# A change to a kernel

A Trainium2 kernel in raw Bass. Each change is traced through the code before it is run; then its result is given, and at the end why.

## The inputs

From the reference program:

~~~python
D_MODEL = 1024
BATCH = 1
SEQ = 256
DEPTH = 2
GRID_W = 64
CTX_LEN = 256
N_EVEN = (DEPTH + 1) // 2
N_ODD = DEPTH // 2
N_MOD = 6
NORM_EPS = 1e-6
ROPE_BASE = 10000.0
Q_BLOCK = 128
NEG_INF = -1e30
A_GROUPS = 4
A_GROUP_DIM = 128
A_WIDTH = A_GROUPS * A_GROUP_DIM
CHUNK = 128
B_HEADS = 4
B_HEAD_DIM = 64
B_WIDTH = B_HEADS * 2 * B_HEAD_DIM
EVEN_IN = 2 * A_WIDTH + 3 * B_WIDTH
C_HEADS = 8
C_HEAD_DIM = 64
C_WIDTH = C_HEADS * C_HEAD_DIM
WIN_H = 8
WIN_W = 16
D_HEADS = 4
D_NOPE = 64
D_ROPE = 32
D_VDIM = 128
Q_LORA = 256
KV_LORA = 128
D_WIDTH = D_HEADS * D_VDIM
ODD_IN = 3 * C_WIDTH + Q_LORA + KV_LORA + D_ROPE
MIX_WIDTH = A_WIDTH + B_WIDTH
D_FF = 2816
N_EXPERTS = 8
TOP_K = 2
D_FF_EXPERT = 3584
kernel_name = 'hybrid_diffusion_trunk'
~~~

The reference program's inputs, by name, type and shape:

~~~text
x: float32 [1, 256, 1024]
c: float32 [1, 1024]
ctx: float32 [1, 256, 1024]
c_ctx: float32 [1024]
w_mod: float32 [2, 1024, 6144]
b_mod: float32 [2, 6144]
norm_g: float32 [2, 4, 1024]
ev_w_in: float32 [1, 1024, 2560]
ev_w_out: float32 [1, 1024, 1024]
sgu_w: float32 [1, 4, 128, 128]
sgu_b: float32 [1, 4, 128]
sgu_g: float32 [1, 512]
diff_lq1: float32 [1, 64]
diff_lk1: float32 [1, 64]
diff_lq2: float32 [1, 64]
diff_lk2: float32 [1, 64]
diff_subln_g: float32 [1, 128]
ffn_w1: float32 [1, 1024, 2816]
ffn_w3: float32 [1, 1024, 2816]
ffn_w2: float32 [1, 2816, 1024]
od_w_in: float32 [1, 1024, 1952]
od_w_out: float32 [1, 1024, 1024]
na_rpb: float32 [1, 8, 15, 31]
mla_gq: float32 [1, 256]
mla_w_uq: float32 [1, 256, 384]
mla_gkv: float32 [1, 128]
mla_w_ukv: float32 [1, 128, 768]
router_w: float32 [1, 1024, 8]
moe_w1: float32 [1, 8, 1024, 3584]
moe_w3: float32 [1, 8, 1024, 3584]
moe_w2: float32 [1, 8, 3584, 1024]
~~~

## The kernel

This version passes the check below. Parts that the changes do not touch are left out, as marked.

~~~python
import math
import numpy as np
import concourse.bass as bass
from concourse import mybir
from contextlib import ExitStack
F32 = mybir.dt.float32
F32R = mybir.dt.float32r
I32 = mybir.dt.int32
U32 = mybir.dt.uint32
ALU = mybir.AluOpType
ACT = mybir.ActivationFunctionType
AX = mybir.AxisListType.X
P = 128
D = 1024
KT = D // P
CTX = 256
TOK = 512
SEQ = 256
TT = TOK // P
EPS = 1e-6
GRID = 64
WIN_W = 16
RPB_W = 31
ROWS = SEQ // GRID
REPEAT = GRID + 1
A_W = 512
EV_IN = 2560
OD_IN = 1952
FF = 2816
FT = FF // P
NE = 8
FFE = 3584
JE = FFE // 512
UNIT = 2048
NRAW = 6
NSPLIT = 2
NSP_E = 3
CAP = 128
LAM_INIT = 0.8 - 0.6 * math.exp(-0.3 * 0)
C_ID, C_ONE, C_R0, C_R1, C_TRI, C_IOTA, C_MASK, C_NEG = 0, 128, 256, 384, 480, 608, 736, 800
C_SEL = 864
C_ALL = 896
V_NG, V_C, V_GQ, V_GKV, V_SUB, V_SG, V_ALL = 0, 64, 80, 82, 83, 84, 88
# ... lines 44 to 64 left out
    def angles(dim):
        n = dim // 4
        inv = (1.0 / (np.float32(10000.0) ** (np.arange(n, dtype=np.float32) / np.float32(n)))).astype(np.float32)
        row, col = (t // GRID).astype(np.float32), (t % GRID).astype(np.float32)
        return np.concatenate([row[:, None] * inv, col[:, None] * inv], axis=-1).astype(np.float32)
# ... lines 70 to 77 left out
    def cols(m, c0, n=256):
        return [(0, (KT, n), m.rearrange("(k p) n -> p k n", p=P)[:, :, c0:c0 + n])]
    def mods(l, m0, m1):
        return [("split", f"mod{l}", cols(w["w_mod"][l], 256 * m)) for m in range(m0, m1)]
# ... lines 82 to 90 left out
    down = w["ffn_w2"][0].rearrange("(k p) n -> p k n", p=P)
    units += [("split", "down", [(0, (2, D), down[:, 2 * s:2 * s + 2, :])]) for s in range(FT // 2)]
    od = w["od_w_in"][0]
# ... lines 94 to 101 left out
NORMS = ["n0", "sub0", "sub1", "sub2", "sub3", "n1", "n2", "n3", "n4", "cq", "ckv", "n5", "n6", "n7"]
def expert_order():
    order = [("a", 0), ("b", 0)]
    for j in range(1, JE):
        order += [("a", j), ("b", j), ("d", j - 1)]
    return order + [("d", JE - 1)]
ORDER = expert_order()
NU = 2 * len(ORDER)
XBANK = (7, 2)
CBANK = (6, 7, 2, 3)
def trunk(nc, w, out):
    ctx = ExitStack()
    with ctx:
        def sb(name, shape, dt=F32):
            return ctx.enter_context(nc.sbuf_tensor(name, shape, dt))
        sems = {}
        def S(name):
            if name not in sems:
                sems[name] = ctx.enter_context(nc.semaphore(name))
            return sems[name]
        RAW = sb("raw_weights", [P, NRAW, UNIT])
        SPH = sb("split_high", [P, NSPLIT, UNIT], F32R)
        SPL = sb("split_low", [P, NSPLIT, UNIT], F32R)
        X = sb("residual", [P, KT, TOK])
        HH = sb("h_high", [P, KT, TOK], F32R)
        HL = sb("h_low", [P, KT, TOK], F32R)
        Y = sb("y", [P, KT, TOK])
        CON = sb("constants", [P, C_ALL])
        TAB = sb("angles", [P, 4, SEQ])
        IDR = sb("ident_r", [P, P], F32R)
        BM = sb("b_mod_cols", [P, 96])
        VC = sb("vector_cols", [P, V_ALL])
        SC = sb("silu_c", [P, KT, 2])
        SCR = sb("silu_c_halves", [P, 4 * KT + P], F32R)
        MROW = sb("mod_row_buffers", [36, 512])
        MT = sb("mod_tiles", [64, 2, P])
        MOD = sb("modulation", [P, 2, 48, 2])
        VEC = sb("affine", [P, 2, 4, KT, 2])
        SM = sb("small", [P, 64])
        OVS = ExitStack()
        OV = OVS.enter_context(nc.sbuf_tensor("overlay", [P, 12288], F32))
        OVS.close()
        MP = sb("expert_onehot", [P, 2, NE + 1, CAP], F32R)
        MPT = sb("expert_onehot_t", [P, NE + 1, SEQ], F32R)
        XEH, XEL = sb("xe_high", [P, KT, CAP], F32R), sb("xe_low", [P, KT, CAP], F32R)
        GTH, GTL = sb("gt_high", [P, 2, 512], F32R), sb("gt_low", [P, 2, 512], F32R)
        YEH, YEL = sb("ye_high", [P, D], F32R), sb("ye_low", [P, D], F32R)
        PS = [ctx.enter_context(nc.psum_tensor(f"bank{i}", [P, 512], F32)) for i in range(8)]
        ident, ones = CON[:, C_ID:C_ID + P], CON[:, C_ONE:C_ONE + P]
        tri = CON[:, C_TRI:C_TRI + P]
        def ov(a, n, *shape):
            v = OV[:, a:a + n]
            if len(shape) == 2:
                return v.rearrange("p (a b) -> p a b", a=shape[0])
            return v
        SQ, TMP, HF, RS = ov(0, 1024, 2, 512), ov(1024, 1024, 2, 512), ov(2048, 1024, 2, 512), ov(3072, 512)
        QK, V, U = ov(0, 4096, 8, 512), ov(4096, 2048, 4, 512), ov(6144, 2048, 4, 512)
        SV, OUN = ov(8192, 2048, 4, 512), ov(10240, 2048, 4, 512)
        WST, SBB = Y[:, 7, :], Y[:, 6, :]
        PB = Y[:, 0:4, :]
        PT = Y[:, 4:6, :]
        QC, KC, VCT = ov(0, 1024, 4, 256), ov(1024, 2048, 4, 512), ov(3072, 2048, 4, 512)
        CQ, CKV = ov(5120, 512, 2, 256), ov(5632, 512)
        KD, VD, QD = ov(6144, 2048, 4, 512), ov(8192, 2048, 4, 512), ov(10240, 1024, 4, 256)
        BT = ov(11264, 512, 2, 256)
        G = ov(0, FT * 512, FT, 512)
        HFULL = Y[:, :, 256:512]
        YACC = Y[:, :, 0:256]
        HTH = HH[:, 0:4, :].rearrange("p (t f) n -> p t (f n)", t=2)
        HTL = HL[:, 0:4, :].rearrange("p (t f) n -> p t (f n)", t=2)
        YG, GE, SIL = X[:, 0:4, 0:256], X[:, 4:6, 0:256], X[:, 6:8, 0:256]
        RT = ov(10752, 512)
        OUTT = ov(4096, 2048, 2, 1024)
        UNITS = weight_units(w)
        need, count = [], [0] * NRAW
        release, ns, nd = [], 0, 0
        split_at, direct_at = [], []
        of = {}
        full_after = []
        for r, (kind, stage, parts) in enumerate(UNITS):
            count[r % NRAW] += 16 * len(parts)
            need.append(count[r % NRAW])
            if kind == "split":
                of.setdefault(stage, []).append(ns)
                full_after.append((full_after[-1] if ns else 0)
                                  + (0 if stage == "down" else 1 if stage[:3] == "mod" else 2))
                ns += 1
                split_at.append(r)
                release.append(("split_low_done", ns))
            elif kind == "latent":
                latent_at = r
                release.append(("mla_full", 12))
            else:
                nd += 1
                direct_at.append(r)
                release.append(("direct_used", nd))
        stage_of = [UNITS[r][1] for r in split_at]
        def run(stage):
            s, last, out_, i = of[stage][0], of[stage][-1], [], 0
            while s <= last or (s < ns and stage_of[s][:3] == "mod"):
                mod = stage_of[s][:3] == "mod"
                out_.append((s, None if mod else i))
                i += not mod
                s += 1
            return out_
        mod_index = {s: i for i, s in enumerate(of["mod0"] + of["mod1"])}
        def raw_of(r):
            return RAW[:, r % NRAW, :]
        def esplit(u):
            g = u % NSP_E
            if g < NSPLIT:
                return SPH[:, g, :], SPL[:, g, :]
            return (HH[:, 4:8, :].rearrange("p a b -> p (a b)"), HL[:, 4:8, :].rearrange("p a b -> p (a b)"))
        def item_used(b, e, i):
            return S("e_slots"), e * NU + (b * NE * NU + NSP_E + 2 * i + 2)
        def halves(c0):
            return [(0, 0, 256), (1, 256, 512)] if c0 == 0 else [(1, 0, 256)]
        def norm(name, nt, src, width, dim, ready, scratch=(SQ, RS)):
            return dict(name=name, nt=nt, src=src, width=width, dim=dim, ready=ready, sq=scratch[0], rs=scratch[1])
        def xs(c0):
            return lambda t: X[:, t, c0:TOK]
        def ys(c0):
            return lambda t: Y[:, t, c0:TOK]
        N = {
# ... lines 226 to 245 left out
        def norm_root(name):
            return S("norm_root"), N[name]["index"] + 1
        def act_square(act, n, t):
            act.wait_ge(S(n["ready"][0]), n["ready"][1](t))
            if t >= 2:
                act.wait_ge(S("squares_used"), n["tiles_before"] + t - 1)
            act.activation(n["sq"][:, t % 2, :n["width"]], n["src"](t), ACT.Square).then_inc(S("squares"), 1)
        def act_squares(act, n):
            for t in range(n["nt"]):
                act_square(act, n, t)
        def act_root(act, n):
            act.wait_ge(S("squares_used"), n["tiles_before"] + n["nt"])
            act.activation(n["rs"][:, :n["width"]], PS[6][:, :n["width"]], ACT.Sqrt,
                           bias=SM[:, 0:1], scale=1.0 / n["dim"]).then_inc(S("norm_root"), 1)
        def pe_sum(pe, n, t):
            pe.wait_ge(S("squares"), n["tiles_before"] + t + 1)
            pe.matmul(PS[6][:, :n["width"]], ones, n["sq"][:, t % 2, :n["width"]],
                      start=(t == 0), stop=(t == n["nt"] - 1)).then_inc(S("squares_used"), 1)
        def pe_sums(pe, n):
            for t in range(n["nt"]):
                pe_sum(pe, n, t)
        own_steps = [0]
        def link(dve, ins):
            own_steps[0] += 1
            ins.then_inc(S("vector_step"), 1)
            dve.wait_ge(S("vector_step"), own_steps[0])
        def dve_rstd(dve, n):
            dve.wait_ge(*norm_root(n["name"]))
            r = n["rs"][:, :n["width"]]
            link(dve, dve.reciprocal(r, r))
        def mod_vectors(l, which):
            return VEC[:, l, 2 * which], MOD[:, l, 24 * which:24 * which + 8]
        def dve_modulate(dve, n, c0, full=False):
            nt, wd = n["nt"], n["width"]
            def tmp(t):
                if t >= 2:
                    dve.wait_ge(S(n["name"] + "_h"), t - 1)
                dve.tensor_tensor(TMP[:, t % 2, :wd], n["src"](t), RS[:, :wd], ALU.mult)\
                   .then_inc(S(n["name"] + "_tmp"), 1)
            tmp(0)
            tmp(1)
            for t in range(nt):
                if not full:
                    dve.wait_ge(S(n["name"] + "_hh"), t + 1)
                    dve.tensor_tensor(HL[:, t, c0:TOK], HF[:, t % 2, :wd], HH[:, t, c0:TOK].bitcast(F32),
                                      ALU.subtract).then_inc(S(n["name"] + "_hl"), 1)
                if t + 2 < nt:
                    tmp(t + 2)
        def act_modulate(act, n, l, which, c0, full=False):
# ... lines 295 to 311 left out
            def tmp(t):
                dve.tensor_tensor(TMP[:, t % 2, :wd], n["src"](t), RS[:, :wd], ALU.mult)\
                   .then_inc(S(n["name"] + "_tmp"), 1)
# ... lines 315 to 323 left out
                    last = dve.scalar_tensor_tensor(xt, TMP[:, t % 2, a0:a1], gg[:, t, v:v + 1], xt,
                                                    ALU.mult, ALU.add)
                last.then_inc(S(n["name"] + "_res"), 1)
        def act_split(act, s):
            r = split_at[s]
            act.wait_ge(S(f"raw{r % NRAW}"), need[r])
            if s >= NSPLIT:
                act.wait_ge(*unit_used(s - NSPLIT))
            act.activation(SPH[:, s % NSPLIT, :], raw_of(r), ACT.Copy).then_inc(S("split_high_done"), 1)
        def dve_split(dve, s):
            dve.wait_ge(S("split_high_done"), s + 1)
            dve.tensor_tensor(SPL[:, s % NSPLIT, :], raw_of(split_at[s]), SPH[:, s % NSPLIT, :].bitcast(F32),
                              ALU.subtract).then_inc(S("split_low_done"), 1)
        def upto(eng, one):
            at = [0]
            def to(s):
                while at[0] <= min(s, ns - 1):
                    one(eng, at[0])
                    at[0] += 1
            return to
        def three(pe, ps, wh, wl, xh, xl, first, last):
            pe.matmul(ps, wh, xh, start=first, stop=False)
            pe.matmul(ps, wh, xl, start=False, stop=False)
            return pe.matmul(ps, wl, xh, start=False, stop=last)
        def bank_full(s, j):
            return S("bank_full"), full_after[s] - 1 + j
        def unit_used(s):
            if s in of["down"]:
                return S("gk_used"), 2 * of["down"].index(s) + 2
            return S("bank_full"), full_after[s]
        def gemm_unit(pe, s, kind, c0, banks, free, hready=None, offs=(0, 128)):
            hi, lo = SPH[:, s % NSPLIT, :], SPL[:, s % NSPLIT, :]
            pe.wait_ge(S("split_low_done"), s + 1)
            for j in range(2):
                if free[j] is not None:
                    pe.wait_ge(*free[j])
                parts = 1 if kind == "f" else 2
                for q in range(parts):
                    for k in range(KT):
                        if hready is not None and j == 0 and q == 0:
                            pe.wait_ge(S(hready), k + 1)
                        if kind == "f":
                            a = slice(256 * k + offs[j], 256 * k + offs[j] + P)
                            m = three(pe, banks[j][:, :TOK - c0], hi[:, a], lo[:, a], HH[:, k, c0:TOK],
                                      HL[:, k, c0:TOK], k == 0, k == KT - 1)
                        else:
                            tt = 2 * j + q
                            a, b = slice(P * tt, P * tt + P), slice(256 * k, 256 * k + 256)
                            m = three(pe, banks[j][:, 256 * q:256 * q + 256], HH[:, k, a], HL[:, k, a],
                                      hi[:, b], lo[:, b], k == 0, k == KT - 1)
                if j == 0:
                    m.then_inc(S("bank_full"), 1)
            m.then_inc(S("bank_full"), 1)
        def pe_mod(pe, s):
            i = mod_index[s]
            if i % 2 == 0 and i >= 2:
                pe.wait_ge(S("mod_rows"), i // 2)
            pe.wait_ge(S("split_low_done"), s + 1)
            o = PS[7][:, 256 * (i % 2):256 * (i % 2) + 256]
            for k in range(KT):
                for half in (SPH, SPL):
                    last = pe.matmul(o, SCR[:, 4 * k:4 * k + P], half[:, s % NSPLIT, 256 * k:256 * k + 256],
                                     start=(k == 0 and half is SPH), stop=(k == KT - 1 and half is SPL))
            last.then_inc(S("bank_full"), 1)
        def act_mod(act, s):
            i = mod_index[s]
            if i % 2 == 0:
                return
            n = i // 2
            act.wait_ge(*unit_used(s))
            if n >= 6:
                act.wait_ge(S(f"mod_moved{n % 2}"), 64 * ((n - 4) // 2))
# ... lines 396 to 398 left out
            if n < 4:
                move_rows(act, n, f"first_moved{n % 2}")
        def move_rows(eng, n, moved):
            eng.wait_ge(S("mod_rows"), n + 1)
            if n >= 8 and n % 4 == 0:
                eng.wait_ge(S("mod_full"), n // 4 - 1)
            for r in range(4):
                eng.dma_start(MT[16 * r + 4 * (n % 4):16 * r + 4 * (n % 4) + 4, (n // 4) % 2, :],
                               MROW[32 * (n % 2) + r:32 * (n % 2) + r + 1, :].rearrange("r (m c) -> r m c", m=4))\
                    .then_inc(S(moved), 16)
        def pe_mod_third(pe, t):
            for b in range(2):
                if t == 0:
                    pe.wait_ge(S(f"first_moved{b}"), 64 * 2)
                else:
                    pe.wait_ge(S(f"mod_moved{b}"), 64 * 2 * t)
            pe.matmul(PS[6][:, 0:32], MT[0:64, t % 2, :], CON[0:64, C_SEL:C_SEL + 32],
                      start=True, stop=True).then_inc(S("mod_full"), 1)
        def dve_mod_third(dve, t):
            l, m0 = t // 3, 16 * (t % 3)
            dve.wait_ge(S("mod_full"), t + 1)
            dve.tensor_tensor(MOD[:, l, m0:m0 + 16, :], PS[6][:, 0:32].rearrange("p (m v) -> p m v", v=2),
                              BM[:, 48 * l + m0:48 * l + m0 + 16].rearrange("p (m o) -> p m o", o=1)
                              .to_broadcast([P, 16, 2]), ALU.add).then_inc(S("mod_evac"), 1)
            dve.wait_ge(S("mod_evac"), t + 1)
        def dve_affine(dve, l, which, plus_one, m):
            g = VC[:, V_NG + 8 * (4 * l + which):V_NG + 8 * (4 * l + which) + 8]\
                .rearrange("p (m o) -> p m o", o=1).to_broadcast([P, KT, 2])
            return dve.scalar_tensor_tensor(VEC[:, l, which], MOD[:, l, m:m + 8, :], plus_one, g, ALU.add, ALU.mult)
# ... lines 428 to 450 left out
        NB_ = len(att1) - 8
        def pe_attention(pe, a, units):
            def scores(i):
                u = units[i]
                if i >= 2:
                    pe.wait_ge(S(f"exp{a}"), i - 1)
                for m in range(len(u["q"])):
                    last = pe.matmul(PS[2 * (i % 2) + m][:, :P * u["nk"]], u["q"][m], u["k"][m],
                                     start=True, stop=True)
                last.then_inc(S(f"scores{a}"), 1)
# ... lines 461 to 564 left out
        def pe_sgu(pe, g):
            if g >= 2:
                pe.wait_ge(S("sgu_mixed"), g - 1)
            for t in range(TT):
                last = pe.matmul(PS[2 + g % 2][:, P * t:P * t + P], SV[:, t, P * g:P * g + P], WST[:, P * g:P * g + P],
                                 start=True, stop=True)
            last.then_inc(S("sgu_full"), 1)
        def dve_sgu(dve, g):
            t1 = Y[:, 4 + g % 2, :]
            dve.wait_ge(S("sgu_full"), g + 1)
            if g >= 2:
                dve.wait_ge(S("sgu_out"), g - 1)
            bias = SBB[:, P * g:P * g + P].rearrange("p (o n) -> p o n", o=1).to_broadcast([P, TT, P])
            dve.scalar_tensor_tensor(t1.rearrange("p (t n) -> p t n", t=TT),
                                     PS[2 + g % 2][:, :].rearrange("p (t n) -> p t n", t=TT),
                                     VC[:, V_SG + g:V_SG + g + 1], bias, ALU.mult, ALU.add)\
               .then_inc(S("sgu_mixed"), 1)
            dve.wait_ge(S("sgu_mixed"), g + 1)
            dve.tensor_tensor(U[:, g, :], t1, U[:, g, :], ALU.mult).then_inc(S("sgu_out"), 1)
        def ropes(l):
            if l == 0:
                return [(QK[:, t, CTX:TOK], CON[:, C_R0:C_R0 + P], TAB[:, 0, :], TAB[:, 1, :]) for t in range(8)]
            r, c, s = CON[0:96, C_R1:C_R1 + 96], TAB[0:96, 2, :], TAB[0:96, 3, :]
            return [(QD[0:96, h, :], r, c, s) for h in range(4)] + [(KD[0:96, h, CTX:TOK], r, c, s) for h in range(4)]
        def pe_rope(pe, l, ready, tiles=range(8)):
            for i in tiles:
                x, r, c, s = ropes(l)[i]
                pe.wait_ge(*ready(i))
                if i >= 2:
                    pe.wait_ge(S(f"rot_sin{l}"), i - 1)
                pe.matmul(PS[4 + i % 2][0:x.shape[0], :SEQ], r, x, start=True, stop=True).then_inc(S(f"rot{l}"), 1)
        def dve_rope(dve, l, tiles=range(8)):
            for i in tiles:
                x, r, c, s = ropes(l)[i]
                n = x.shape[0]
                t1, t2 = Y[0:n, i % 2, 0:256], Y[0:n, i % 2, 256:512]
                dve.wait_ge(S(f"rot{l}"), i + 1)
                if i >= 2:
                    dve.wait_ge(S(f"roped{l}"), i - 1)
                dve.tensor_tensor(t1, PS[4 + i % 2][0:n, :SEQ], s, ALU.mult).then_inc(S(f"rot_sin{l}"), 1)
                link(dve, dve.tensor_tensor(t2, x, c, ALU.mult))
                dve.wait_ge(S(f"rot_sin{l}"), i + 1)
                dve.tensor_tensor(x, t1, t2, ALU.add).then_inc(S(f"roped{l}"), 1)
        block = ctx.enter_context(nc.Block())
        @block.sync
        def _(sp):
# ... lines 611 to 624 left out
            def load(r):
                for off, shape, src in UNITS[r][2]:
                    n = int(np.prod(shape))
                    dst = raw_of(r)[:, off:off + n]
                    if len(shape) == 2:
                        dst = dst.rearrange("p (k n) -> p k n", k=shape[0])
                    sp.dma_start(dst, src).then_inc(S(f"raw{r % NRAW}"), 16)
            def expert_load(b, e, u):
                kind, j = ORDER[u // 2]
                i = u % 2
                if kind == "d":
                    src = w["moe_w2"][0][e].rearrange("(k p) n -> p k n", p=P)[:, 4 * j + 2 * i:4 * j + 2 * i + 2, :]
                    dst = RAW[:, u % NRAW, :].rearrange("p (k n) -> p k n", k=2)
                else:
                    m = w["moe_w1" if kind == "a" else "moe_w3"][0][e].rearrange("(k p) n -> p k n", p=P)
                    src = m[:, 4 * i:4 * i + 4, 512 * j:512 * j + 512]
                    dst = RAW[:, u % NRAW, :].rearrange("p (k n) -> p k n", k=4)
                sp.dma_start(dst, src).then_inc(S(f"eraw{u % NRAW}"), 16)
            def experts(b):
                g0 = b * NE * NU
                for u in range(NRAW):
# ... lines 646 to 648 left out
                    else:
                        sp.wait_ge(S("e_low"), g0 - NRAW + u + 1)
                    expert_load(b, 0, u)
                with sp.Fori(0, NE - 1) as e:
# ... lines 653 to 707 left out
        def _(act):
# ... lines 709 to 729 left out
            for g, s in run("ev"):
# ... lines 731 to 734 left out
                for j in range(2):
                    act.wait_ge(*bank_full(g, j))
                    b = PS[j]
                    if s < 2:
# ... lines 739 to 746 left out
                        dst = V[:, 2 * j:2 * j + 2, 256 * (s - 8):256 * (s - 7)]
                        act.activation(dst, b[:, :].rearrange("p (t n) -> p t n", t=2), ACT.Copy)\
                           .then_inc(S("ev_evac"), 1)
                if s == 4:
                    act.wait_ge(S("sgu_var"), 1)
                    act.activation(SM[:, 36:40], SM[:, 32:40].rearrange("p (t c) -> p t c", c=2)[:, :, 1] if False
                                   else SM[:, 28:32], ACT.Sqrt, bias=SM[:, 0:1]).then_inc(S("sgu_std"), 1)
            act.wait_ge(*unit_used(of["ev"][-1]))
            for g in range(4):
                act.wait_ge(S("sgu_out"), g + 1)
# ... lines 757 to 767 left out
            for g, s in run("evo"):
                to(g + 1)
                for j in range(2):
                    act.wait_ge(*bank_full(g, j))
                    act.activation(Y[:, 2 * s + j, :], PS[j][:, :], ACT.Copy).then_inc(S("y_evac0"), 1)
            act_squares(act, N["n1"])
            act_root(act, N["n1"])
            act_squares(act, N["n2"])
            act_root(act, N["n2"])
            act_modulate(act, N["n2"], 0, 1, 0)
            for g, s in run("up"):
# ... lines 779 to 782 left out
                if s % 2 == 0:
                    p = s // 2
                    for j in range(2):
                        act.wait_ge(*bank_full(g, j))
                        if p >= 2:
                            act.wait_ge(S("g_done"), 2 * (p - 2) + j + 1)
                        act.activation(Y[:, 2 * (p % 2) + j, :], PS[(4 * p + j) % 6][:, :], ACT.Silu)\
                           .then_inc(S("silu_done"), 1)
            for k in range(FT):
                act.wait_ge(S("g_done"), k + 1)
                if k == 0:
                    act.wait_ge(*unit_used(of["up"][-1]))
                if k >= 4:
                    act.wait_ge(S("gk_used"), k - 3)
                act.activation(HH[:, k % 4, :], G[:, k, :], ACT.Copy).then_inc(S("gk_high"), 1)
                if k % 2 == 1:
                    to(of["down"][k // 2] + 1)
            act.wait_ge(S("gk_used"), FT)
            for m in range(4):
                act.activation(Y[:, m, :], PS[m][:, :], ACT.Copy).then_inc(S("ffn_evac"), 1)
            act_squares(act, N["n3"])
            act_root(act, N["n3"])
            act_squares(act, N["n4"])
            act_root(act, N["n4"])
            act_modulate(act, N["n4"], 1, 0, 0)
            for g, s in run("od"):
# ... lines 809 to 812 left out
                for j in range(2):
                    act.wait_ge(*bank_full(g, j))
                    b = PS[j]
                    if s < 2:
# ... lines 817 to 828 left out
                        for h in range(4):
                            last = act.activation(KD[64:96, h, :], b[96:128, :], ACT.Copy)
                        last.then_inc(S("od_evac"), 1)
            for n in ("cq", "ckv"):
                act_squares(act, N[n])
                act_root(act, N[n])
            for i in range(12):
# ... lines 836 to 841 left out
                else:
                    act.activation(VD[:, i - 8, :], b[:, :], ACT.Copy).then_inc(S("mla_evac"), 1)
            act.wait_ge(*unit_used(of["odo"][0] - 1))
            act_attention(act, 1, att1)
            for g, s in run("odo"):
                to(g + 1)
                for j in range(2):
                    act.wait_ge(*bank_full(g, j))
                    act.activation(Y[:, 2 * s + j, 256:512], PS[j][:, :SEQ], ACT.Copy).then_inc(S("y_evac1"), 1)
            act_squares(act, N["n5"])
            act_root(act, N["n5"])
            act_squares(act, N["n6"])
            act_root(act, N["n6"])
            act_modulate(act, N["n6"], 1, 1, 256, full=True)
# ... lines 856 to 861 left out
            def experts(b):
# ... lines 863 to 867 left out
                def xe_high(e, r):
                    act.wait_ge(S("xe_full"), e * 2 + (2 * (NE + 1) * b + r + 1))
                    act.activation(XEH[:, 4 * r:4 * r + 4, :], PS[XBANK[r]][:, :].rearrange("p (f n) -> p f n", f=4),
                                   ACT.Copy).then_inc(S("xe_high"), 1)
                def gt_high(e, j):
                    act.wait_ge(S("gt_full"), e * JE + (JE * NE * b + j + 1))
                    act.activation(GTH[:, j % 2, :], PS[6][:, :], ACT.Copy).then_inc(S("gt_high"), 1)
                def ye_high(e):
                    for c in range(2):
                        act.wait_ge(S("yg"), e * 2 + (2 * (NE + 1) * b + c + 1))
                        act.activation(YEH[:, 512 * c:512 * c + 512], YG[:, 2 * c:2 * c + 2, :], ACT.Copy)\
                           .then_inc(S("ye_high"), 1)
                xe_high(0, 0)
                xe_high(0, 1)
                with act.Fori(0, NE) as e:
                    for i, (kind, j) in enumerate(ORDER):
                        for u in (2 * i, 2 * i + 1):
                            act.wait_ge(S(f"eraw{u % NRAW}"), e * (16 * NU // NRAW)
                                        + (16 * (NE * NU // NRAW) * b + 16 * (u // NRAW + 1)))
                            act.wait_ge(S("e_slots"), e * NU + (g0 + u + 1))
                            act.activation(esplit(u)[0], RAW[:, u % NRAW, :], ACT.Copy).then_inc(S("e_high"), 1)
                        if i == 0:
                            ye_high(e)
# ... lines 891 to 915 left out
        def _(dve):
# ... lines 917 to 937 left out
            dve.tensor_tensor(scr[:, :, 2:4], SC[:, :, :], scr[:, :, 0:2].bitcast(F32), ALU.subtract)\
               .then_inc(S("silu_low"), 1)
            to = upto(dve, dve_split)
            for f in range(KT):
                dve.wait_ge(S("x_full"), f + 1)
                dve.tensor_copy(X[:, f, :], PS[f % 2][:, :]).then_inc(S("x_in"), 1)
                to(f)
            to(KT)
            dve.wait_ge(S("direct_used"), 1)
            dve.wait_ge(S("x_in"), KT)
            dve.tensor_copy(WST, PS[2][:, :]).then_inc(S("wst"), 1)
# ... lines 949 to 983 left out
            dve_affine(dve, 0, 3, 0.0, 40).then_inc(S("affine"), 1)
            dve.wait_ge(*unit_used(of["ev"][-1]))
            for g in range(4):
                dve.wait_ge(S("sgu_high"), g + 1)
# ... lines 988 to 1005 left out
            for g, s in run("up"):
                to(g + 1)
                if s is not None and s % 2 == 1:
                    p = s // 2
                    for j in range(2):
                        dve.wait_ge(*bank_full(g, j))
                        dve.wait_ge(S("silu_done"), 2 * p + j + 1)
                        dve.tensor_tensor(G[:, 2 * p + j, :], PS[(4 * p + 2 + j) % 6][:, :],
                                          Y[:, 2 * (p % 2) + j, :], ALU.mult).then_inc(S("g_done"), 1)
                if s == 19:
                    dve_mod_third(dve, 3)
                    dve_affine(dve, 1, 0, 1.0, 8).then_inc(S("affine"), 1)
            dve.wait_ge(S("g_done"), FT)
            for k in range(FT):
                dve.wait_ge(S("gk_high"), k + 1)
                dve.tensor_tensor(HL[:, k % 4, :], G[:, k, :], HH[:, k % 4, :].bitcast(F32), ALU.subtract)\
                   .then_inc(S("gk_low"), 1)
                if k % 2 == 1:
                    to(of["down"][k // 2] + 1)
            dve.wait_ge(S("gk_used"), FT)
            for m in range(4, 8):
                dve.tensor_copy(Y[:, m, :], PS[m][:, :]).then_inc(S("ffn_evac"), 1)
# ... lines 1028 to 1057 left out
            LG, MX = RT[:, 0:16].rearrange("p (t e) -> p t e", t=2), RT[:, 16:32].rearrange("p (t e) -> p t e", t=2)
            IX = RT[:, 32:48].bitcast(U32).rearrange("p (t e) -> p t e", t=2)
            IF = RT[:, 48:64].rearrange("p (t e) -> p t e", t=2)
            EXP, DIF, G1, G2 = RT[:, 64:66], RT[:, 66:68], RT[:, 68:70], RT[:, 70:72]
            SEL = RT[:, 80:96].rearrange("p (t e) -> p t e", t=2)
            GATE = RT[:, 96:112].rearrange("p (t e) -> p t e", t=2)
            T1 = RT[:, 112:128].rearrange("p (t e) -> p t e", t=2)
            T2 = RT[:, 128:144].rearrange("p (t e) -> p t e", t=2)
            POS = RT[:, 144:160].rearrange("p (t e) -> p t e", t=2)
            CNT, GSL = RT[:, 160:168], RT[:, 176:185]
# ... lines 1068 to 1074 left out
            link(dve, last)
            dve.tensor_tensor(DIF, MX[:, :, 1], MX[:, :, 0], ALU.subtract).then_inc(S("top_diff"), 1)
            link(dve, dve.tensor_copy(IF, IX))
            iota8 = CON[:, C_IOTA:C_IOTA + NE]
# ... lines 1079 to 1141 left out
                def gather(e):
                    for r in range(4):
                        dve.wait_ge(S("comb_full"), e * 4 + (4 * (NE + 1) * b + r + 1))
                        acc = YACC[:, 2 * r:2 * r + 2, :]
                        dve.tensor_tensor(acc, PS[CBANK[r]][:, :].rearrange("p (f n) -> p f n", f=2), acc, ALU.add)\
                           .then_inc(S("comb_done"), 1)
                def xe_low(e, r):
                    dve.wait_ge(S("xe_high"), e * 2 + (2 * (NE + 1) * b + r + 1))
                    dve.tensor_tensor(XEL[:, 4 * r:4 * r + 4, :], PS[XBANK[r]][:, :].rearrange("p (f n) -> p f n", f=4),
                                      XEH[:, 4 * r:4 * r + 4, :].bitcast(F32), ALU.subtract)\
                       .then_inc(S("xe_low"), 1)
                def gt_low(e, j):
                    dve.wait_ge(S("gt_high"), e * JE + (JE * NE * b + j + 1))
                    dve.tensor_tensor(GTL[:, j % 2, :], PS[6][:, :], GTH[:, j % 2, :].bitcast(F32), ALU.subtract)\
                       .then_inc(S("gt_low"), 1)
# ... lines 1157 to 1195 left out
        def _(pe):
# ... lines 1197 to 1199 left out
            pe.transpose(PS[1][:, 0:V_ALL], OV[0:V_ALL, P:2 * P], CON[0:V_ALL, C_ID:C_ID + V_ALL])\
              .then_inc(S("cols_full"), 1)
            pe.wait_ge(S("raw0"), need[0])
            for g in range(4):
                last = pe.transpose(PS[2][:, P * g:P * g + P], raw_of(0)[:, P * g:P * g + P], ident)
# ... lines 1205 to 1240 left out
            pe.wait_ge(S("roped0"), 8)
            pe.wait_ge(S("mod_evac"), 3)
            pe_attention(pe, 0, att0)
            for h in range(4):
                if h >= 1:
                    pe.wait_ge(*norm_root(f"sub{h - 1}"))
                pe_sums(pe, N[f"sub{h}"])
            for g, s in run("evo"):
                free = [(S("y_evac0"), 2 * s - 1 + j) if s else None for j in range(2)]
                gemm_unit(pe, g, "f", 0, PS, free, "mix0" if s == 0 else None)
            pe_sums(pe, N["n1"])
            pe.wait_ge(*norm_root("n1"))
            pe_sums(pe, N["n2"])
            for g, s in run("up"):
                if s is None:
# ... lines 1256 to 1264 left out
                gemm_unit(pe, g, "f", 0, [PS[(2 * s + j) % 6] for j in range(2)], free, "n2_hl" if s == 0 else None)
            pe.wait_ge(S("mod_evac"), 4)
            pe.wait_ge(S("g_done"), FT)
            for d in range(FT // 2):
                s = of["down"][d]
                hi, lo = SPH[:, s % NSPLIT, :], SPL[:, s % NSPLIT, :]
                pe.wait_ge(S("split_low_done"), s + 1)
                for r in range(2):
                    k = 2 * d + r
                    pe.wait_ge(S("gk_low"), k + 1)
                    for m in range(8):
                        a = slice(D * r + P * m, D * r + P * m + P)
                        last = three(pe, PS[m][:, :], hi[:, a], lo[:, a], HH[:, k % 4, :], HL[:, k % 4, :],
                                     k == 0, k == FT - 1)
                    last.then_inc(S("gk_used"), 1)
            pe.wait_ge(S("ffn_evac"), 8)
            pe_sums(pe, N["n3"])
            pe.wait_ge(*norm_root("n3"))
            pe_sums(pe, N["n4"])
            for g, s in run("od"):
# ... lines 1285 to 1291 left out
                gemm_unit(pe, g, kind, c0, PS, free, "n4_hl" if s == 0 else None,
                          offs=(96, 128) if s == 7 else (0, 128))
            pe.wait_ge(S("mod_evac"), 5)
            pe_sums(pe, N["cq"])
            pe.wait_ge(*norm_root("cq"))
# ... lines 1297 to 1299 left out
            r = latent_at
            pe.wait_ge(S(f"raw{r % NRAW}"), need[r])
            uq, ukv = raw_of(r)[:, 0:768].rearrange("p (k n) -> p k n", k=2), raw_of(r)[:, 768:1536]
            for i in range(12):
# ... lines 1304 to 1326 left out
            for g, s in run("odo"):
                free = [(S("y_evac1"), 2 * s - 1 + j) if s else None for j in range(2)]
                if s == 0:
                    pe.wait_ge(S("o_evac1"), len(att1))
                gemm_unit(pe, g, "f", 256, PS, free)
            pe.wait_ge(S("mod_evac"), 6)
            pe_sums(pe, N["n5"])
            pe.wait_ge(*norm_root("n5"))
            pe_sums(pe, N["n6"])
            r = direct_at[-1]
            pe.wait_ge(S(f"raw{r % NRAW}"), need[r])
            rw = raw_of(r)[:, 0:64].rearrange("p (k n) -> p k n", k=KT)
            pe.wait_ge(S("n6_h"), KT)
            for t in range(2):
# ... lines 1341 to 1351 left out
            SEL = RT[:, 80:96].rearrange("p (t e) -> p t e", t=2)
            GATE = RT[:, 96:112].rearrange("p (t e) -> p t e", t=2)
# ... lines 1354 to 1361 left out
            def experts(b):
# ... lines 1363 to 1377 left out
                def dispatch(e, r):
                    for f in range(4):
                        n = 0
                        for t in range(2):
                            for half in (HTH, HTL):
                                k = P * (4 * r + f)
                                rhs = MP[:, t, e, :] if isinstance(e, int) else \
                                    MP[:, t, bass.ds(e, 1), :].rearrange("p a n -> p (a n)")
                                last = pe.matmul(PS[XBANK[r]][:, P * f:P * f + P], half[:, t, k:k + P], rhs,
                                                 start=(n == 0), stop=(n == 3))
                                n += 1
                    last.then_inc(S("xe_full"), 1)
# ... lines 1390 to 1409 left out
                def turn(e, j):
                    pe.wait_ge(S("ge_free"), e * JE + (JE * NE * b + j + 2))
                    if j >= 1:
                        pe.wait_ge(S("gt_low"), e * JE + (JE * NE * b + j))
                    g = GE
                    for k in range(4):
                        src = g[:, k // 2, P * (k % 2):P * (k % 2) + P]
                        last = pe.transpose(PS[6][:, P * k:P * k + P], src, ident)
                    last.then_inc(S("gt_full"), 1)
                def down(e, i, j):
                    pe.wait_ge(S("gt_low"), e * JE + (JE * NE * b + j + 1))
                    for q in range(2):
# ... lines 1422 to 1434 left out
                def combine(e):
                    for r in range(4):
                        pe.wait_ge(S("ye_low"), e * 2 + (2 * (NE + 1) * b + r // 2 + 1))
                        for f in range(2):
                            k = P * (2 * r + f)
                            o = PS[CBANK[r]][:, 256 * f:256 * f + 256]
                            rhs = MPT[:, e, :] if isinstance(e, int) else \
                                MPT[:, bass.ds(e, 1), :].rearrange("p a n -> p (a n)")
                            pe.matmul(o, YEH[:, k:k + P], rhs, start=True, stop=False)
                            last = pe.matmul(o, YEL[:, k:k + P], rhs, start=False, stop=True)
                        last.then_inc(S("comb_full"), 1)
                with pe.Fori(0, NE) as e:
                    pe.wait_ge(S("xe_low"), e * 2 + (2 * (NE + 1) * b + 2))
                    for i, (kind, j) in enumerate(ORDER):
# ... lines 1449 to 1460 left out
                        elif j < JE - 1:
                            down(e, i, j).then_inc(S("e_slots"), 1)
                            if j == JE - 2:
                                dispatch(e + 1, 0)
                                turn(e, JE - 1)
                                dispatch(e + 1, 1)
                        else:
                            down(e, i, j).then_inc(S("e_slots"), 1)
                combine(NE)
            pe.sem_inc(S("ge_free"), 1)
# ... lines 1471 to 1481 left out
_INS = ["x", "c", "ctx", "c_ctx", "w_mod", "b_mod", "norm_g", "ev_w_in", "ev_w_out", "sgu_w", "sgu_b", "sgu_g",
# ... lines 1483 to 1485 left out
def kernel(**inputs):
# ... lines 1487 to 1491 left out
    arrays["rpb"] = np.ascontiguousarray(np.tile(used, (1, 1, REPEAT)))
    arrays["consts"], arrays["angles"] = constants()
    w = {}
    for n, a in arrays.items():
        w[n] = nc.dram_tensor(f"in_{n}", a.shape, mybir.dt.from_np(a.dtype), kind="ExternalInput").ap()
    out = nc.dram_tensor("out_0", (1, SEQ, D), F32, kind="ExternalOutput").ap()
# ... lines 1498 to 1501 left out
~~~

## The check

Each version is built for the chip and then run in the instruction-level simulator with its race detector on. The run must end, and the outputs must be finite and agree with the reference within bounds. A version can fail by a data race, a semaphore race, a deadlock, NaN or inf, wrong values, a read of memory that it has not written, or a refusal by the build. The simulator fills memory that was never written with NaN and refuses most reads of bytes that still belong to an earlier tile.

## Change 1, to the kernel above

~~~diff
--- before.py
+++ after.py
@@ -187,7 +187,7 @@
                                   + (0 if stage == "down" else 1 if stage[:3] == "mod" else 2))
                 ns += 1
                 split_at.append(r)
-                release.append(("split_low_done", ns))
+                release.append(("split_low_done", 2 * ns))
             elif kind == "latent":
                 latent_at = r
                 release.append(("mla_full", 12))
@@ -204,6 +204,7 @@
                 i += not mod
                 s += 1
             return out_
+        token_major = [of["ev"][i] for i in (2, 3, 8, 9)] + [of["od"][i] for i in (4, 5)]
         mod_index = {s: i for i, s in enumerate(of["mod0"] + of["mod1"])}
         def raw_of(r):
             return RAW[:, r % NRAW, :]
@@ -264,6 +265,10 @@
         def pe_sums(pe, n):
             for t in range(n["nt"]):
                 pe_sum(pe, n, t)
+        def pe_sum_pair(pe, n, s):
+            if s >= 0:
+                pe_sum(pe, n, 2 * s)
+                pe_sum(pe, n, 2 * s + 1)
         own_steps = [0]
         def link(dve, ins):
             own_steps[0] += 1
@@ -324,21 +329,35 @@
                     last = dve.scalar_tensor_tensor(xt, TMP[:, t % 2, a0:a1], gg[:, t, v:v + 1], xt,
                                                     ALU.mult, ALU.add)
                 last.then_inc(S(n["name"] + "_res"), 1)
-        def act_split(act, s):
+        def half_of(s, j, a):
+            if s in of["down"]:
+                return a[:, D * j:D * j + D]
+            return a.rearrange("p (k n) -> p k n", k=KT)[:, :, P * j:P * j + P]
+        def half_free(s, j):
+            old = s - NSPLIT
+            if s in of["down"] and old in of["down"]:
+                return S("gk_used"), 2 * of["down"].index(old) + j + 1
+            if s in of["down"] or old in of["down"] or old in token_major:
+                return unit_used(old)
+            return bank_full(old, j) if stage_of[old][:3] != "mod" else unit_used(old)
+        def act_split(act, s, j):
             r = split_at[s]
-            act.wait_ge(S(f"raw{r % NRAW}"), need[r])
+            if j == 0:
+                act.wait_ge(S(f"raw{r % NRAW}"), need[r])
             if s >= NSPLIT:
-                act.wait_ge(*unit_used(s - NSPLIT))
-            act.activation(SPH[:, s % NSPLIT, :], raw_of(r), ACT.Copy).then_inc(S("split_high_done"), 1)
-        def dve_split(dve, s):
-            dve.wait_ge(S("split_high_done"), s + 1)
-            dve.tensor_tensor(SPL[:, s % NSPLIT, :], raw_of(split_at[s]), SPH[:, s % NSPLIT, :].bitcast(F32),
-                              ALU.subtract).then_inc(S("split_low_done"), 1)
+                act.wait_ge(*half_free(s, j))
+            act.activation(half_of(s, j, SPH[:, s % NSPLIT, :]), half_of(s, j, raw_of(r)), ACT.Copy)\
+               .then_inc(S("split_high_done"), 1)
+        def dve_split(dve, s, j):
+            dve.wait_ge(S("split_high_done"), 2 * s + j + 1)
+            dve.tensor_tensor(half_of(s, j, SPL[:, s % NSPLIT, :]), half_of(s, j, raw_of(split_at[s])),
+                              half_of(s, j, SPH[:, s % NSPLIT, :]).bitcast(F32), ALU.subtract)\
+               .then_inc(S("split_low_done"), 1)
         def upto(eng, one):
             at = [0]
-            def to(s):
-                while at[0] <= min(s, ns - 1):
-                    one(eng, at[0])
+            def to(s, j=1):
+                while at[0] <= min(2 * s + j, 2 * ns - 1):
+                    one(eng, at[0] // 2, at[0] % 2)
                     at[0] += 1
             return to
         def three(pe, ps, wh, wl, xh, xl, first, last):
@@ -353,8 +372,8 @@
             return S("bank_full"), full_after[s]
         def gemm_unit(pe, s, kind, c0, banks, free, hready=None, offs=(0, 128)):
             hi, lo = SPH[:, s % NSPLIT, :], SPL[:, s % NSPLIT, :]
-            pe.wait_ge(S("split_low_done"), s + 1)
             for j in range(2):
+                pe.wait_ge(S("split_low_done"), 2 * s + (1 if kind == "f" and offs[j] + P <= P else 2))
                 if free[j] is not None:
                     pe.wait_ge(*free[j])
                 parts = 1 if kind == "f" else 2
@@ -378,7 +397,7 @@
             i = mod_index[s]
             if i % 2 == 0 and i >= 2:
                 pe.wait_ge(S("mod_rows"), i // 2)
-            pe.wait_ge(S("split_low_done"), s + 1)
+            pe.wait_ge(S("split_low_done"), 2 * s + 2)
             o = PS[7][:, 256 * (i % 2):256 * (i % 2) + 256]
             for k in range(KT):
                 for half in (SPH, SPL):
@@ -747,6 +766,7 @@
                         dst = V[:, 2 * j:2 * j + 2, 256 * (s - 8):256 * (s - 7)]
                         act.activation(dst, b[:, :].rearrange("p (t n) -> p t n", t=2), ACT.Copy)\
                            .then_inc(S("ev_evac"), 1)
+                    to(g + 2, j)
                 if s == 4:
                     act.wait_ge(S("sgu_var"), 1)
                     act.activation(SM[:, 36:40], SM[:, 32:40].rearrange("p (t c) -> p t c", c=2)[:, :, 1] if False
@@ -770,7 +790,9 @@
                 for j in range(2):
                     act.wait_ge(*bank_full(g, j))
                     act.activation(Y[:, 2 * s + j, :], PS[j][:, :], ACT.Copy).then_inc(S("y_evac0"), 1)
-            act_squares(act, N["n1"])
+                    to(g + 2, j)
+                for j in range(2):
+                    act_square(act, N["n1"], 2 * s + j)
             act_root(act, N["n1"])
             act_squares(act, N["n2"])
             act_root(act, N["n2"])
@@ -788,6 +810,9 @@
                             act.wait_ge(S("g_done"), 2 * (p - 2) + j + 1)
                         act.activation(Y[:, 2 * (p % 2) + j, :], PS[(4 * p + j) % 6][:, :], ACT.Silu)\
                            .then_inc(S("silu_done"), 1)
+                        to(g + 2, j)
+                else:
+                    to(g + 2)
             for k in range(FT):
                 act.wait_ge(S("g_done"), k + 1)
                 if k == 0:
@@ -795,8 +820,7 @@
                 if k >= 4:
                     act.wait_ge(S("gk_used"), k - 3)
                 act.activation(HH[:, k % 4, :], G[:, k, :], ACT.Copy).then_inc(S("gk_high"), 1)
-                if k % 2 == 1:
-                    to(of["down"][k // 2] + 1)
+                to(of["down"][k // 2] + 1, k % 2)
             act.wait_ge(S("gk_used"), FT)
             for m in range(4):
                 act.activation(Y[:, m, :], PS[m][:, :], ACT.Copy).then_inc(S("ffn_evac"), 1)
@@ -829,6 +853,7 @@
                         for h in range(4):
                             last = act.activation(KD[64:96, h, :], b[96:128, :], ACT.Copy)
                         last.then_inc(S("od_evac"), 1)
+                    to(g + 2, j)
             for n in ("cq", "ckv"):
                 act_squares(act, N[n])
                 act_root(act, N[n])
@@ -848,7 +873,9 @@
                 for j in range(2):
                     act.wait_ge(*bank_full(g, j))
                     act.activation(Y[:, 2 * s + j, 256:512], PS[j][:, :SEQ], ACT.Copy).then_inc(S("y_evac1"), 1)
-            act_squares(act, N["n5"])
+                    to(g + 2, j)
+                for j in range(2):
+                    act_square(act, N["n5"], 2 * s + j)
             act_root(act, N["n5"])
             act_squares(act, N["n6"])
             act_root(act, N["n6"])
@@ -941,8 +968,7 @@
             for f in range(KT):
                 dve.wait_ge(S("x_full"), f + 1)
                 dve.tensor_copy(X[:, f, :], PS[f % 2][:, :]).then_inc(S("x_in"), 1)
-                to(f)
-            to(KT)
+                to(f + 1)
             dve.wait_ge(S("direct_used"), 1)
             dve.wait_ge(S("x_in"), KT)
             dve.tensor_copy(WST, PS[2][:, :]).then_inc(S("wst"), 1)
@@ -1012,6 +1038,7 @@
                         dve.wait_ge(S("silu_done"), 2 * p + j + 1)
                         dve.tensor_tensor(G[:, 2 * p + j, :], PS[(4 * p + 2 + j) % 6][:, :],
                                           Y[:, 2 * (p % 2) + j, :], ALU.mult).then_inc(S("g_done"), 1)
+                        to(g + 2, j)
                 if s == 19:
                     dve_mod_third(dve, 3)
                     dve_affine(dve, 1, 0, 1.0, 8).then_inc(S("affine"), 1)
@@ -1020,8 +1047,7 @@
                 dve.wait_ge(S("gk_high"), k + 1)
                 dve.tensor_tensor(HL[:, k % 4, :], G[:, k, :], HH[:, k % 4, :].bitcast(F32), ALU.subtract)\
                    .then_inc(S("gk_low"), 1)
-                if k % 2 == 1:
-                    to(of["down"][k // 2] + 1)
+                to(of["down"][k // 2] + 1, k % 2)
             dve.wait_ge(S("gk_used"), FT)
             for m in range(4, 8):
                 dve.tensor_copy(Y[:, m, :], PS[m][:, :]).then_inc(S("ffn_evac"), 1)
@@ -1248,7 +1274,8 @@
             for g, s in run("evo"):
                 free = [(S("y_evac0"), 2 * s - 1 + j) if s else None for j in range(2)]
                 gemm_unit(pe, g, "f", 0, PS, free, "mix0" if s == 0 else None)
-            pe_sums(pe, N["n1"])
+                pe_sum_pair(pe, N["n1"], s - 1)
+            pe_sum_pair(pe, N["n1"], 3)
             pe.wait_ge(*norm_root("n1"))
             pe_sums(pe, N["n2"])
             for g, s in run("up"):
@@ -1268,9 +1295,9 @@
             for d in range(FT // 2):
                 s = of["down"][d]
                 hi, lo = SPH[:, s % NSPLIT, :], SPL[:, s % NSPLIT, :]
-                pe.wait_ge(S("split_low_done"), s + 1)
                 for r in range(2):
                     k = 2 * d + r
+                    pe.wait_ge(S("split_low_done"), 2 * s + r + 1)
                     pe.wait_ge(S("gk_low"), k + 1)
                     for m in range(8):
                         a = slice(D * r + P * m, D * r + P * m + P)
@@ -1328,9 +1355,10 @@
                 free = [(S("y_evac1"), 2 * s - 1 + j) if s else None for j in range(2)]
                 if s == 0:
                     pe.wait_ge(S("o_evac1"), len(att1))
+                    pe.wait_ge(S("mod_evac"), 6)
                 gemm_unit(pe, g, "f", 256, PS, free)
-            pe.wait_ge(S("mod_evac"), 6)
-            pe_sums(pe, N["n5"])
+                pe_sum_pair(pe, N["n5"], s - 1)
+            pe_sum_pair(pe, N["n5"], 3)
             pe.wait_ge(*norm_root("n5"))
             pe_sums(pe, N["n6"])
             r = direct_at[-1]
~~~

### Trace

1. The diff in order.
   - `release`: the RAW release value becomes `2 * ns`.
   - `token_major`: ev units 2, 3, 8, 9 and od units 4, 5.
   - `pe_sum_pair`: two PS[6] sums per call.
   - `half_of`, `half_free`, `act_split`, `dve_split`, `upto`: each 2048-column unit is split in two halves of SPH/SPL. `split_high_done` and `split_low_done` now count halves.
   - `gemm_unit`, `pe_mod`, down loop: waits of `2*s+1` or `2*s+2`.
   - ACT ev, evo, up, od, odo: an added `to(g + 2, j)`. Down: `to(..., k % 2)`. The n1 and n5 squares move into the evo and odo loops.
   - DVE: `to(f + 1)` in the X loop, `to(g + 2, j)` in up, half steps in down.
   - PE: n1 and n5 sums in pairs between gemms on PS[6]; the `mod_evac` 6 wait moves before the first odo gemm.

2. Half geometry. For a normal unit, half j is `[:, :, P * j:P * j + P]` of `(k n)`, so columns 256k+128j to +127, 1024 elements per partition. For down it is columns 1024j to 1024j+1023. The two halves tile the slot. The source in `raw_of`, the F32R destination and the bitcast operand have the same shape, all in SBUF. RAW is waited for at j=0 and half 1 follows on the same queue under that wait.

3. Counts. Unit s, half j raises the sems to 2s+j+1. A kind "f" gemm with `offs` (0,128) at j=0 has 0+128<=128 and waits 2s+1, reading only columns 256k to 256k+127, which is half 0. At j=1 it waits 2s+2. The odd case is od unit 7 with `offs=(96, 128)`: 96+128=224, so j=0 waits 2s+2 and reads both halves. Token-major takes 2, as does `pe_mod`. Down unit s, r=0 reads columns below 1024 and waits 2s+1; r=1 waits 2s+2. All agree with the readers.

4. Is a half overwritten while PE still reads it? For old unit s-2 of kind "f", half 0 waits `bank_full(old, 0)`, which is `full_after-1`, incremented by the last j=0 matmul. MATMULs complete in program order, as the Trainium skill's TensorE page states, so earlier reads are finished. The j=1 matmuls read columns 128 to 255 only. For od unit 7, j=0 reads halves 0 and 1, j=1 reads half 1; half 0 is free after j=0 and half 1 waits for j=1. That holds too.

5. Token-major units read `hi[:, 256k:256k+256]` in both banks, so `unit_used` is required. V evacuation uses `256 * (s - 8)`, matching ev 8, 9; the SGU variance wait at s==4 fits SV at 2, 3; 1536 od columns over 256 give units 4, 5 for the values. The `kind` lines are left out, but the widths agree. Mod units go to `unit_used`.

6. Layout changes. down[0] and down[1] follow interleaved-layout units: `s in of["down"]` gives `unit_used(old)`. The first od unit follows down: `old in of["down"]` gives gk_used 2*index+2. Between downs, half j waits gk_used 2*index+j+1, the count after k=2d+j. No layout mixes with a live reader.

7. SPL. DVE waits only for the high half; ACT had waited for PE, and PE had waited for the low half, so DVE's previous SPH read and SPL write are ordered before the new writes. The chain holds per half, because PE's j=0 waited 2s+1.

8. Down loop deadlock? ACT at k=10 writes HH[10%4], then splits unit index 6 half 0, waiting gk_used 2*4+0+1=9, the end of k=8. PE at k=8 needs gk_low 9 (DVE, after gk_high 9, already issued) and unit index 4 half 0, split at step 6. DVE at k=8 splits index 5 half 0, whose high came from ACT at k=8. It advances. At k=0 down[1] is already split: the last `to(g + 2)` of the up loop waited for the end of an up unit and copied it. At k=20, 21 the target is the first od unit and waits gk_used 20, the end of k=19, since old is down index 9. Fine.

9. Up loop. ACT even s: after silu j, `to(g + 2, j)` waits for bank j of g, just waited for. Odd s: `to(g + 2)` waits for PE to finish g. Bank (2s+j)%6 was last used by unit s-3, an even unit there, emptied by ACT's earlier silu. DVE at odd s waits for the high halves from ACT's else branch, which needs no gate product of this unit. At s=20, j=0 may target a down unit and wait bank_full(g,1); PE's bank there is freed by unit 17, a DVE product of p=8, whose own split wait is met by ACT at unit 17. No cycle.

10. evo squares. ACT after unit s writes squares 2s, 2s+1; t=2 needs `squares_used` base+1. PE runs gemm 0, gemm 1, sums 0 and 1, gemm 2, sums 2 and 3, gemm 3, sums 4 to 7. At s=1 ACT waits for sum 0, whose square came at s=0. At s=2, t=4 needs sum 2, after gemm 2, with square 2 written at s=1. At s=3, t=7 needs sum 5, issued after gemm 3. `act_root` waits for 8. Every wait is reachable. The gemms need y_evac0 2s-1+j, incremented before the squares.

11. PS[6] and scratch. The evo gemms use PS[0], PS[1], so the open group in PS[6] keeps its bits. sub3's root reads PS[6] earlier on ACT's FIFO queue, and "mix0" 8 gates the first gemm. If n1 uses the default SQ, OV 0 to 1023 overlays QK, last read by attention, finished before. The `N` table is left out, so its scratch is not confirmed.

12. odo. The same schedule repeats, with `o_evac1` covering attention. PS[6] also holds the sixth mod third; the moved wait puts its evacuation before n5's first sum, which now comes after gemm 1. Can `mod_evac` 6 be reached before any odo gemm? PE's third 5 must lie before the loop, since its loop body and the old wait are printed. DVE's place for it is in lines 1028 to 1057. If it stood after the odo splits, evo-style `to(g+1)` for the third unit would need PE progress and everything would stop. The layer-0 analogue has affine columns 40 done well before evo. Not decided by the printed lines.

13. X loop. `to(f + 1)` at f needs the ACT half of unit f+1, hence PE's use of unit f-1. PE's x transposes f+1 and f+2 need only copies DVE already made. At f=7 this reaches unit 8, as `to(KT)` did. PE's left-out order could hurt.

14. Earlier RAW demand. ACT now asks for raw g+2 just after evacuating g rather than at the top of the next turn. No `mod_rows` increment lies between those two points, so the row moves add no cycle there. At the tail `min(2 * s + j, 2 * ns - 1)` clamps. Any left-out wait on split counts outside `release` cannot be seen.

15. Weighing. The riskiest new access is ACT writing half 0 of a slot while PE reads half 1; `bank_full(old, j)` with the disjoint 128-column slices closes it. What remains is the unseen place of DVE's sixth mod third. The printed lines show no fault, so a pass is expected, with deadlock the main alternative.

Verdict before the run: it passes the check (chance of passing: 79 in 100).

### Result

The version passed the check.

## Why change 1 passed

A near version failed with a data race:

~~~text
RaceCondition: Single-core race (core 0)
READ(split_high) without proper synchronization with prior op WRITE(split_high) which is Activation instruction #517, but this READ is only synchronized with Activation instructions through #516.
Prior Instruction I-2579 : ACT Activation wait:S[bank_full]>=131 out=[dt.float32r@split_high_set+128:[[4096, 128], [256, 8], [1, 128]]] in=[dt.float32@raw_weights_set+10368:[[12288, 128], [256, 8], [1, 128]], 0, 1, 0] func=ActivationFunctionType.Copy  update:S[split_high_done]++1
[cut]
~~~

From that version to this one:

~~~diff
--- before.py
+++ after.py
@@ -374,5 +374,5 @@
             hi, lo = SPH[:, s % NSPLIT, :], SPL[:, s % NSPLIT, :]
             for j in range(2):
-                pe.wait_ge(S("split_low_done"), 2 * s + (1 if kind == "f" and j == 0 else 2))
+                pe.wait_ge(S("split_low_done"), 2 * s + (1 if kind == "f" and offs[j] + P <= P else 2))
                 if free[j] is not None:
                     pe.wait_ge(*free[j])
~~~

The easiest place to break is the early start of `gemm_unit` on half of a unit. `half_of` cuts each 256-column group at column 128, so a bank may start at count 2s+1 only if its 128 columns lie in 0 to 127. Od unit 7 has `offs=(96, 128)`: bank 0 reads columns 96 to 223, of which 96 come from half 1. The line `(1 if kind == "f" and offs[j] + P <= P else 2)` gives 96+128=224, above 128, so the matmuls wait for 2s+2.

The near version tested `j == 0` and waited for 2s+1 there. Its message names a write of `split_high_set+128` with pattern `[256, 8], [1, 128]`, which is half 1 of slot 0, by Activation #517. The read is ordered only through #516. The message does not say what #516 is; by ACT's order it is the Copy of half 0 of the same unit. The message does not print the reader. The one line that differs changes the wait only for bank 0 of od unit 7, so the reader is that bank's matmuls; an ordinary j=0 bank of a kind "f" unit with offset 0 never touches half 1.

Overwriting is covered as well: `half_free` frees half 0 at `bank_full(old, 0)`, and bank 1 of a kind "f" unit reads only columns 128 to 255. For token-major units it falls back to `unit_used(old)`. The rule, that a wait must cover every half the operand reads, comes from the code and the message.

The trace in hindsight. The forecast was right. Step 3 decided it: it singled out `offs=(96, 128)`, computed 224 and found the wait 2s+2, exactly where the near version raced. Step 4 closed the reverse direction, reuse of a half under a running gemm.

Step 5 rested partly on the unseen `kind` lines, step 11 on the unseen `N` table, step 12 on where DVE does the sixth mod third, step 13 on PE's unseen order, and step 14 on possible unseen waits. The pass settles these for the simulator: no deadlock from the moved `mod_evac` wait or from `to(f + 1)`, and no race on the norm scratch or on unseen split counts. No chip run is shown.

To carry over. When a buffer fill is split into parts with a count per part, compare each reader's real column range, odd offsets such as 96 included, with the part its wait covers. Then check the same ranges against the wait that lets each part be overwritten.
